# A change to a kernel

A Trainium2 kernel in raw Bass. Each change is traced through the code before it is run; then its result is given, and at the end why.

## The inputs

From the reference program:

~~~python
D_MODEL = 1024
BATCH = 1
SEQ = 512
DEPTH = 2
GRID_W = 64
CTX_LEN = 256
N_MIXERS = 2
D_FF = 4 * D_MODEL
N_MOD = 6
NORM_EPS = 1e-6
MLA_HEADS = 8
MLA_NOPE = 128
MLA_ROPE = 64
MLA_V = 128
MLA_Q_RANK = 384
MLA_KV_RANK = 256
ROPE_BASE = 10000.0
Q_BLOCK = 128
GLA_HEADS = 4
GLA_DK = D_MODEL // 2 // GLA_HEADS
GLA_DV = D_MODEL // GLA_HEADS
GLA_GATE_RANK = 16
GLA_TAU = 16.0
GLA_CHUNK = 64
N_MIXERS_2 = 4
DN_ALPHA = (2.0 * DEPTH) ** 0.25
DN_BETA = (8.0 * DEPTH) ** -0.25
LN_EPS = 1e-5
GDN_HEADS = 8
GDN_DK = D_MODEL // GDN_HEADS
GDN_DV = D_MODEL // GDN_HEADS
GDN_CONV = 4
GDN_CHUNK = 64
RET_HEADS = 4
RET_DK = D_MODEL // RET_HEADS
RET_DV = 2 * D_MODEL // RET_HEADS
RET_CHUNK = 128
RET_ROPE_BASE = 10000.0
GMLP_CHUNK = 128
GMLP_WIDTH = 2 * D_MODEL
GMLP_GROUPS = 8
SB_HEADS = 16
SB_DH = D_MODEL // SB_HEADS
SB_BLOCK = 128
FFN_HIDDEN = ((8 * D_MODEL // 3 + 255) // 256) * 256
FFN_CONV = 3
F32 = jnp.float32
_drawn_inputs = setup_inputs
def setup_inputs(seed=0):
    out = dict(first_inputs(seed))
    for name, value in second_inputs(seed + 1).items():
        if name != "x":
            out[name + "_2"] = value
    return out
def setup_inputs(seed=0):
    import zlib
    import numpy as np
    out = dict(_drawn_inputs(seed))
    spreads = {}
    factors = {'mla_g_q': 8.0,
     'mla_g_kv': 5.35,
     'gla_b_gate': 3.069,
     'gla_g_o': 51.139,
     'cond_b_2': 34.928,
     'ada_b_2': 4.539,
     'ffn_conv_b_2': 8.0,
     'gdn_norm_w_2': 21.352}
    for name, (base, spread) in spreads.items():
        noise = np.random.default_rng([zlib.crc32(name.encode()), seed]).standard_normal(out[name].shape)
        drawn = base * np.exp(spread * noise) if base else spread * noise
        out[name] = jnp.asarray(drawn.astype(out[name].dtype))
    for name, factor in factors.items():
        out[name] = (out[name] * factor).astype(out[name].dtype)
    return out
~~~

## The kernel

This version passes the check below. Parts that the changes do not touch are left out, as marked.

~~~python
import numpy as np
import concourse.bass as bass
from concourse import mybir
from contextlib import ExitStack
ACT = mybir.ActivationFunctionType
ALU = mybir.AluOpType
F32 = mybir.dt.float32
F32R = mybir.dt.float32r
U32 = mybir.dt.uint32
XY = mybir.AxisListType.XY
P = 128
D = 1024
DB = D // P
CTX, SEQ = 256, 512
T = CTX + SEQ
HALF = T // 2
# ... lines 17 to 20 left out
MLA_H, NOPE, ROPE, Q_RANK, KV_RANK = 8, 128, 64, 384, 256
GLA_H, GLA_DV, GATE_RANK = 4, 256, 16
# ... lines 23 to 26 left out
LT = SEQ // P
LEVELS = [1, 2, 4, 8, 16, 32, 64]
VEC = {}
# ... lines 30 to 42 left out
STAGES = [
# ... lines 44 to 60 stand in the diff
GROUP0, UNIT0, GROUPS, UNITS, SPLIT0 = {}, {}, {}, {}, {}
_g = _u = _w = 0
for _s, _n, _gi, _ui in STAGES:
# ... lines 64 to 67 left out
    assert _gi % 2 == 0 and _ui % 2 == 0
# ... lines 69 to 75 stand in the diff
MOD_IT = MOD_CHUNKS // 4
MOD_PIECES = (MOD_IT * DB, MOD_IT * DB, DB)
# ... lines 78 to 84 left out
FIRST_USES = (FIRST_PIECES + FIRST_LOOP * (MLA_H // 2)) // FIRST_SLOTS
# ... lines 86 to 98 left out
        self.eng, self.sem, self.n, self.it, self.per, self.local = eng, sem, 0, None, 0, 0
    def did(self, ins):
        ins.then_inc(self.sem, 1)
        if self.it is None:
            self.n += 1
        else:
            self.local += 1
    def settle(self):
        v = self.n if self.it is None else self.it * self.per + (self.n + self.local)
        self.eng.wait_ge(self.sem, v)
    def enter(self, it, per):
        self.it, self.per, self.local = it, per, 0
    def leave(self, iterations):
        assert self.local == self.per, (self.local, self.per)
        self.n, self.it = self.n + iterations * self.per, None
def first_and_second_block(nc, A, out):
    ctx = ExitStack()
    with ctx:
        def sb(name, shape, dt=F32):
            return ctx.enter_context(nc.sbuf_tensor(name, shape, dt))
        def sem(name):
            return ctx.enter_context(nc.semaphore(name))
        def overlay(name, words, shape):
            with ExitStack() as below:
                if words:
                    below.enter_context(nc.sbuf_tensor(name + "_below", [P, words], F32))
                return below.enter_context(nc.sbuf_tensor(name, shape, F32R))
# ... lines 126 to 128 left out
        ident, ones = base_tab[:, 0:P], base_tab[:, P:2 * P]
        tab = sb("tab", [P, 2048])
# ... lines 131 to 134 left out
        ln_col = sb("ln_col", [P, 3, 2, DB])
# ... lines 136 to 146 stand in the diff
            def first(name, shape, dt=F32):
                return plain.enter_context(nc.sbuf_tensor(name, shape, dt))
            hT = first("hT", [P, DB, T])
# ... lines 150 to 160 left out
        x_lo = sb("x_lo", [P, DB, T], F32R)
        hid_hi, hid_lo = sb("hid_hi", [P, DB, T], F32R), sb("hid_lo", [P, DB, T], F32R)
        x_hi = sb("x_hi", [P, DB, T], F32R)
# ... lines 164 to 168 left out
        sc = ctx.enter_context(nc.psum_tensor("sc", [P, 2, 2, 512], F32))
        at = [0]
        def carve(*shape):
            n = int(np.prod(shape))
            a = arena[:, at[0]:at[0] + n]
            at[0] += n
            assert at[0] <= FFB * T, at[0]
            if len(shape) == 1:
                return a
            names = " ".join(f"a{i}" for i in range(len(shape)))
            return a.rearrange(f"p ({names}) -> p {names}", **{f"a{i}": s for i, s in enumerate(shape)})
# ... lines 180 to 182 left out
        at[0] = 0
        o_tok = carve(LT, D)
        at[0] = 0
# ... lines 186 to 188 left out
        at[0] = 0
        y_mla = carve(DB, T)
        at[0] = 0
        y_gla = carve(DB, SEQ)
        at[0] = 0
        hid2 = carve(HIDB, SEQ)
        at[0] = 2 * HIDB * SEQ
# ... lines 196 to 198 left out
        at[0] = 0
# ... lines 200 to 213 left out
        first_acc = carve(2, 2, MOD_N)
# ... lines 215 to 241 stand in the diff
        d_cp = carve(2, 2, SEQ + 3)
# ... lines 243 to 262 left out
        at[0] = D_OUT_AT
        d_out = carve(GDN_H, SEQ)
        at[0] = 0
# ... lines 266 to 283 left out
        keep64, tri_fb = tab[:, 0:T], tab[:, T:T + 2 * P]
# ... lines 285 to 290 left out
        gate1_in, ab_in = sem("gate1_in"), sem("ab_in")
        tab_in, rtab_in = sem("tab_in"), sem("rtab_in")
        gate2_in = sem("gate2_in")
# ... lines 294 to 303 left out
        acc_ready = sem("acc_ready")
# ... lines 305 to 324 left out
        p_max, p_exp, p_ready = sem("p_max"), sem("p_exp"), sem("p_ready")
# ... lines 326 to 331 stand in the diff
        d_rows, d_cols, d_ga, d_gc = sem("d_rows"), sem("d_cols"), sem("d_ga"), sem("d_gc")
# ... lines 333 to 344 left out
        def unit(stage, j):
            return acc[:, (UNIT0[stage] + j) % 2]
        def flat(a):
            return a.rearrange("p a n -> p (a n)")
        def halves(a):
            return a.rearrange("p (h n) -> p h n", h=2)
        def chunks(a):
            return a.rearrange("p e (c n) -> p (e c) n", n=P)
        def loaded(eng, stage, it, j):
            g = GROUP0[stage] + j
            eng.wait_ge(w_loaded[g % 2], 16 * (g // 2 + 1) + it * (8 * GROUPS[stage]))
# ... lines 356 to 361 stand in the diff
            return a.rearrange("p (a n) -> p a n", a=2)
        def x_hole(k):
            return x_hi_holes[:, :, k * T:k * T + CTX]
        def x_parts(n, k):
# ... lines 366 to 371 stand in the diff
            if stage == "mla_out":
                return [(h, HALF, x_lo[:, k, t], attn_lo[:, k, t]) for h, t in ((0, slice(0, HALF)), (1, slice(HALF, T)))]
            if stage == "ret_out":
                hi = x_lo[:, k, CTX:T] if k < DB else x_hi_seq[:, k - DB, :]
                return [(0, SEQ, hi, wide_lo[:, k, :])]
            return [(0, SEQ, x_lo[:, k, CTX:T], {"gla_out": g_out_lo, "gdn_out": d_out_lo}[stage][:, k, :])]
        def finished(eng, stage, it, j):
            eng.wait_ge(acc_ready, UNIT0[stage] + j + 1 + it * UNITS[stage])
        def emptied(eng, stage, it, j):
            u = UNIT0[stage] + j
            eng.wait_ge(acc_free[u % 2], u // 2 + 1 + it * (UNITS[stage] // 2))
        def claim(eng, stage, it, j):
            u = UNIT0[stage] + j
            if u >= 2:
                eng.wait_ge(acc_free[u % 2], u // 2 + it * (UNITS[stage] // 2))
        def free(ins, stage, j):
            ins.then_inc(acc_free[(UNIT0[stage] + j) % 2], 1)
        def squared(name, b):
            return sq[:, min(b, 1)] if name in ADDED else sq[:, (NORMS[name][1] + b) % 2]
        def col(name, i):
            t, r, _ = VEC[name]
            return cols[:, t, r + i:r + i + 1]
# ... lines 394 to 396 left out
        def dyncol(name, i):
            t, r, _ = VEC[name]
            return cols[:, t, bass.ds(i + r, 1)]
        def level_unit(l):
            return 8 if l < 4 else 10
        def level(l, e, it, heads=12):
# ... lines 403 to 405 left out
        def piece(phase, it, p, by=1):
# ... lines 407 to 411 left out
        def loop_piece(it, p, by=1):
            return by * ((FIRST_PIECES + p) // FIRST_SLOTS + 1) + it * (by * FIRST_LOOP // FIRST_SLOTS)
        rows = lambda a: a.rearrange("(r p) -> r p", p=P)
# ... lines 415 to 430 left out
        def _(sp):
# ... lines 432 to 456 left out
            def mlp(i):
                w1, w2 = blocks(A["mlp_w1"][i]), blocks(A["mlp_w2"][i])
                with sp.Fori(0, 4) as it:
                    for g in range(8):
                        if g < 4:
                            load(f"mlp{i}", it, g, w1[:, :, bass.ds(it * D + g * 256, 256)], DB, 256)
                        else:
# ... lines 464 to 471 stand in the diff
            uq, ukv = blocks(A["mla_w_uq"][0]), blocks(A["mla_w_ukv"][0])
            with sp.Fori(0, MLA_H // 2) as it:
                s = slot_free("mla_pair", it, 0)
                dst = wring[s][:, 0:3 * 384].rearrange("p (k n) -> p k n", k=3)
                for e in range(2):
                    n, r = e * NOPE, 2 * NOPE + e * ROPE
                    sp.dma_start(dst[:, :, n:n + NOPE], uq[:, :, bass.ds(it * 384 + e * (NOPE + ROPE), NOPE)]).then_inc(
                        uq_in if e else w_loaded[s], 16)
                    sp.dma_start(dst[:, :, r:r + ROPE], uq[:, :, bass.ds(it * 384 + (e * (NOPE + ROPE) + NOPE), ROPE)]).then_inc(uq_in, 16)
                load("mla_pair", it, 1, ukv[:, :, bass.ds(it * 512, 512)], 2, 512)
# ... lines 482 to 491 stand in the diff
                load("gla_head", it, 3, gr[:, :, bass.ds(it * GLA_DV, GLA_DV)], DB, GLA_DV)
            in_columns("gla_out", A["gla_w_o"][0], 256, DB)
            sp.wait_ge(g_done, GLA_H + 1)
# ... lines 495 to 562 left out
        def _(pe):
            def group(stage, it, j, k, n):
                s = loaded(pe, stage, it, j)
                begun[0] = True
                return wring[s][:, 0:k * n].rearrange("p (k n) -> p k n", k=k)
            begun = [False]
            def mm(o, lhsT, rhs, start, stop):
                ins = pe.matmul(o, lhsT, rhs, start=start, stop=stop)
                if begun[0]:
                    ins.then_inc(w_used, 1)
                    begun[0] = False
                return ins
# ... lines 575 to 577 left out
            def linear(u, w, m, x, n, nk, rows=P, at=0, after=None):
                for k in range(nk):
                    block_ready(k, after)
                    if n == T:
                        for h in range(2):
                            last = mm(u[at:at + rows, h, 0:HALF], w[:, k, m:m + rows],
                                      x(k)[:, h * HALF:(h + 1) * HALF], k == 0, k == nk - 1)
                    else:
                        last = mm(u[at:at + rows, 0, 0:n], w[:, k, m:m + rows], x(k), k == 0, k == nk - 1)
                return last
            def square_sum(name, n, blocks=None):
                _, b0, nb = NORMS[name]
                for b in blocks or range(nb):
# ... lines 591 to 596 left out
# ... lines 597 to 609 stand in the diff
            def mean_sum(stage, i):
# ... lines 611 to 613 left out
                pe.matmul(sc[:, 0, 1, :], ones, xT[:, DB - 1, CTX:T], start=False, stop=True).then_inc(n_mean, 1)
            seq_h = lambda k: hT[:, k, CTX:T]
# ... lines 616 to 765 left out
            def split_group(stage, it, j, k, n):
                g = GROUP0[stage] + j
                pe.wait_ge(w_split, half_group(stage, it, j, 0))
                begun[0] = True
# ... lines 770 to 780 stand in the diff
# ... lines 781 to 810 left out
            def input_split(k, before):
                pe.wait_ge(x_split, before + k + 1)
            def mlp(i, n):
# ... lines 814 to 818 left out
                with pe.Fori(0, 4) as it:
                    w = split_group(S, it, 0, DB, 256)
                    for v in range(2):
# ... lines 822 to 828 stand in the diff
# ... lines 829 to 844 left out
# ... lines 845 to 885 stand in the diff
                                            g_kE[:, d, t * P:(t + 1) * P], ident)
# ... lines 887 to 897 left out
                for d in range(2):
# ... lines 899 to 901 left out
                    for i, t in enumerate(order[d]):
# ... lines 903 to 905 left out
                        last = pe.matmul(u[:, (i % 4) // 2, (i % 2) * 256:(i % 2) * 256 + 256],
# ... lines 907 to 917 stand in the diff
                    for t in range(LT):
# ... lines 919 to 922 left out
                        pe.matmul(o, g_v[:, 2 + t, v], g_AT[:, 1, tok], start=False, stop=False)
# ... lines 924 to 933 stand in the diff
            added_sum("y1m", SEQ)
            pe.wait_ge(ab_in, 48)
            for j in range(2):
                claim(pe, "gdn_gate", 0, j)
                linear(unit("gdn_gate", j), w_ab, 8 * j, seq_h, SEQ, DB, rows=GDN_H,
                       after=32 if j == 0 else None).then_inc(acc_ready, 1)
# ... lines 940 to 971 left out
                def gate_columns(r, ks):
                    for k in ks:
                        last = mm(sc[:, 1, r, :], w[:, k, r * P:(r + 1) * P], seq_h(k), k == 0, k == DB - 1)
                    if DB - 1 in ks:
                        last.then_inc(z_ready, 1)
# ... lines 977 to 1084 left out
            def ffn(i):
                up = f"ffn{i}_up"
                with pe.Fori(0, HIDB // 2) as it:
                    for j in range(2):
                        w = split_group(up, it, j, DB, 256)
# ... lines 1090 to 1096 stand in the diff
                                    last = split_product(unit(up, 0)[:, b:b + 1], w, b * P, k, hole_parts(k), k == 0, k == DB - 1)
# ... lines 1098 to 1130 left out
            with pe.Fori(0, RET_H) as it:
                def columns_of(j, u, first=False):
# ... lines 1133 to 1135 left out
                    for b, k in turn:
# ... lines 1137 to 1143 stand in the diff
                columns_of(1, 1)
# ... lines 1145 to 1207 left out
        def _(act):
# ... lines 1209 to 1236 left out
            def affine(l, q, n, mul0, split=False):
                for b in range(DB):
                    act.wait_ge(n_mul, mul0 + b + 1)
                    if n == T:
                        f(hT[:, b, 0:CTX], hT[:, b, 0:CTX], ACT.Identity, scale=dcol[:, l, q, b, 1:2],
                          bias=mod[:, l, 24 * (q // 2) + b, 1:2])
                    f(hT[:, b, CTX:T], hT[:, b, CTX:T], ACT.Identity, scale=dcol[:, l, q, b, 0:1],
                      bias=mod[:, l, 24 * (q // 2) + b, 0:1]).then_inc(h_ready, 1)
                    if split:
                        high_input(n, b, mul0)
# ... lines 1247 to 1270 left out
            def const(dst, src, s):
                act.dma_start(dst, src).then_inc(s, 16)
# ... lines 1273 to 1299 left out
            with act.Fori(0, MLA_H // 2) as it:
# ... lines 1301 to 1309 left out
                for n in range(2 * QT):
# ... lines 1311 to 1320 left out
                    f(prob[:, n % 2, 0:w], prob[:, n % 2, 0:w], ACT.Copy, scale=small[:, n % 2, 3:4]).then_inc(p_ready, 1)
# ... lines 1322 to 1328 stand in the diff
            def down_highs(stage):
# ... lines 1330 to 1380 left out
            affine(0, 2, T, 8, True)
# ... lines 1382 to 1429 stand in the diff
            high_weights("gla_out", 0, 1)
# ... lines 1431 to 1515 left out
            def layer_norm(name, x0):
                squares(name, x_seq, SEQ, lambda b: act.wait_ge(n_cent, x0 - 32 + b + 1))
                deviation(name, SEQ, D, 1)
# ... lines 1519 to 1603 left out
        def _(dve):
            st = Steps(dve, dve_step)
            tt, ts, stt, cp = dve.tensor_tensor, dve.tensor_scalar, dve.scalar_tensor_tensor, dve.tensor_copy
            MUL, ADD, SUB, MIN, MAX = ALU.mult, ALU.add, ALU.subtract, ALU.min, ALU.max
# ... lines 1608 to 1624 left out
            def normed(name, n, x0=None):
                deviation_of(name)
                over_deviation(hT, n, x0)
# ... lines 1628 to 1829 left out
            def out_y(stage, n, y, name):
                for j in range(8):
# ... lines 1832 to 1839 left out
                    if j >= 2:
# ... lines 1841 to 1847 stand in the diff
                    tt(w_lo[s][:, c], wring[s][:, c], w_hi[s][:, c].bitcast(F32), SUB).then_inc(w_split, 1)
            def low_input(n, b, x0, holes=False):
                dve.wait_ge(x_high, x0 + b + 1)
                if holes:
                    tt(in_two(x_lo[:, b, CTX:T]), in_two(hT[:, b, CTX:T]), x_hole(b).bitcast(F32), SUB).then_inc(x_split, 1)
                    return
                hi = x_hi[:, b, :] if n == T else x_hi_seq[:, b, :]
                tt(x_lo[:, b, T - n:T], hT[:, b, T - n:T], hi.bitcast(F32), SUB).then_inc(x_split, 1)
# ... lines 1856 to 1894 left out
            dve.memset(y_mlp[:, :, :], 0.0)
# ... lines 1896 to 1921 stand in the diff
                    st.did(dve.tensor_tensor_scan(g_G, keep64, g_g, 0.0, MUL, ADD))
                    st.settle()
                    st.did(cp(g_tot[:, d, :], c64(g_G)[:, :, 63]))
                    if d == 1:
                        st.did(tt(g_g, g_G, g_g, SUB))
                        st.settle()
# ... lines 1928 to 1940 stand in the diff
                    st.settle()
# ... lines 1942 to 1948 left out
# ... lines 1949 to 1959 stand in the diff
# ... lines 1960 to 1970 left out
                        else:
                            st.did(ins)
                            if d == 0 and i == 0:
# ... lines 1974 to 1988 stand in the diff
            out_y("gla_out", SEQ, y_gla, "y1")
# ... lines 1990 to 1996 stand in the diff
# ... lines 1997 to 2003 left out
            dve.wait_ge(tab_in, 48)
            dve.tensor_tensor_scan(d_row[:, 1, :], keep128[0:GDN_H, :], rstd[0:GDN_H, 0:SEQ], 0.0, MUL, ADD).then_inc(d_rows, 1)
# ... lines 2006 to 2198 left out
            def layer_norm(name, i, x0=None, holes=False):
                dve.wait_ge(n_mean, i + 1)
                for b in range(DB):
                    stt(xT[:, b, CTX:T], sc[:, 0, 1, :], -1.0 / D, xT[:, b, CTX:T], MUL, ADD).then_inc(n_cent, 1)
                deviation_of(name)
                over_deviation(xT, SEQ, x0, holes)
            def ffn(i):
                up = f"ffn{i}_up"
                def pair(it, last):
# ... lines 2208 to 2236 left out
                    tt(wide_lo[:, bass.ds(it * 2, 2), :], h, hid2_hi[:, bass.ds(it * 2, 2), :].bitcast(F32), SUB).then_inc(h2_split, 1)
# ... lines 2238 to 2243 left out
            out_lows("gdn_out", [d_out[:, b, :] for b in range(GDN_H)])
# ... lines 2245 to 2256 stand in the diff
            tcos, tsin = r_tab[:, 0, :], r_tab[:, 1, :]
            S = "ret_head"
            def ret_head(it, final):
# ... lines 2260 to 2312 left out
            out_lows("ret_out", [r_out[:, b, :] for b in range(2 * DB)])
# ... lines 2314 to 2320 stand in the diff
            layer_norm("ln1f", 3)
            for t in range(LT):
                dve.wait_ge(o_turned, t + 1)
                cp(o_tok[:, t, :], flat(sc[:, t % 2])).then_inc(o_moved, 1)
# ... lines 2325 to 2346 left out
    last = np.zeros((P, P), f)
# ... lines 2348 to 2372 left out
    arrays, A = {}, {}
    for name, a in given.items():
        arrays[f"in_{name}"] = a
        A[name] = nc.dram_tensor(f"in_{name}", a.shape, _mybir.dt.from_np(a.dtype), kind="ExternalInput").ap()
# ... lines 2377 to 2380 left out
~~~

## The check

Each version is built for the chip and then run in the instruction-level simulator with its race detector on. The run must end, and the outputs must be finite and agree with the reference within bounds. A version can fail by a data race, a semaphore race, a deadlock, NaN or inf, wrong values, a read of memory that it has not written, or a refusal by the build. The simulator fills memory that was never written with NaN and refuses most reads of bytes that still belong to an earlier tile.

## Change 1, to the kernel above

~~~diff
--- before.py
+++ after.py
@@ -44,17 +44,18 @@
     ("ada", 1, 4, 0),
     ("mla_in", 1, 2, 6), ("mla_rope", 1, 0, 2), ("mla_pair", 4, 2, 34), ("mla_out", 1, 4, 8),
     ("mlp0", 4, 8, 16),
-    ("gla_gate", 1, 0, 2), ("gla_head", 4, 4, 16), ("gla_out", 1, 4, 8),
+    ("gla_head", 4, 4, 16), ("gla_out", 1, 4, 8),
     ("mlp1", 4, 8, 16),
     ("gdn_gate", 1, 2, 2), ("gdn_pair", 4, 4, 28), ("gdn_out", 1, 4, 8),
     ("ffn0_up", 11, 2, 2), ("ffn0_down", 4, 4, 2),
     ("ret_head", 4, 6, 12), ("ret_out", 1, 8, 8),
     ("ffn1_up", 11, 2, 2), ("ffn1_down", 4, 4, 2),
 ]
-SPLIT = ("mla_out", "mlp0", "gla_out", "mlp1", "gdn_out", "ffn0_up", "ffn0_down", "ret_head", "ret_out",
+SPLIT = ("mla_out", "mlp0", "gla_head", "gla_out", "mlp1", "gdn_out", "ffn0_up", "ffn0_down", "ret_head", "ret_out",
          "ffn1_up", "ffn1_down")
 HALF_COLS = {s: 1024 for s in SPLIT}
 HALF_COLS["ffn0_down"] = HALF_COLS["ffn1_down"] = HIDB * P // 4
+HALF_COLS["gla_head", 0] = HALF_COLS["gla_head", 1] = DB * P // 2
 OUT0, _o = {}, 0
 for _s, _n in (("mla_out", DB), ("gla_out", DB), ("gdn_out", DB), ("ret_out", 2 * DB)):
     OUT0[_s], _o = _o, _o + _n
@@ -69,7 +70,9 @@
     if _s == "gdn_pair":
         _g -= 2
 ATTN_AT, G_OUT_AT, D_OUT_AT = 18 * T + 2048, 20288, 20240
-HOLE = 14072
+HOLE = 13688
+GATE_AT = 32
+GATES = GATE_AT + GATE_RANK
 MOD_SLOTS = (3, 3, 4)
 MOD_N = 512
 MOD_CHUNKS = 6 * D // MOD_N
@@ -136,11 +139,12 @@
         eps = sb("eps", [P, 2])
         sq = sb("sq", [P, 2, T])
         rstd = sb("rstd", [P, T])
-        gate1 = sb("gate1", [P, DB, 2, GATE_RANK])
-        gate2 = sb("gate2", [GATE_RANK, 2, P])
+        gate2 = sb("gate2", [GATE_AT + GATE_RANK, P])
         w_ab = sb("w_ab", [P, DB, 16])
         a_dt = sb("a_dt", [GDN_H, 3])
+        gate1_lo, gate1_hi = (overlay(f"gate1_{n}", i * DB * GATES, [P, DB, GATES]) for i, n in enumerate(("lo", "hi")))
         rows_or_mod = sb("rows_or_mod", [P, 2, SEQ])
+        gate1 = rows_or_mod.rearrange("p a n -> p (a n)")[:, 0:DB * GATES].rearrange("p (k r) -> p k r", k=DB)
         d_row = rows_or_mod[0:GDN_H]
         d_col = sb("d_col", [P, 5, LT, GDN_H])
         with ExitStack() as plain:
@@ -215,27 +219,33 @@
         first_slot = carve(MOD_N)
         small = d_col[:, 0, 0, :].rearrange("p (a n) -> p a n", a=2)
         at[0] = 0
-        hgate = carve(2, T)
+        hgate = carve(T)
+        at_q = at[0]
         g_q = carve(SEQ)
         g_k = carve(T)
         g_v = carve(QT, GLA_DV)
-        g_r = carve(2, SEQ)
         g_z = carve(2, T)
-        g_l = carve(T)
-        g_o = g_z[:, :, 0:SEQ]
+        g_qS = g_z[:, :, 0:SEQ]
+        at_S = at[0]
         g_g = carve(T)
         g_G = carve(T)
+        at[0] = at_q
+        g_kEt = carve(2, 5 * P)
+        at[0] = at_S
+        g_S = carve(2, 5, GLA_DV)
+        g_qt = carve(2, SEQ)
+        g_kt = carve(2, SEQ)
+        g_ke = carve(2, T)
+        g_AT = carve(2, SEQ)
+        assert at[0] == 2 * DB * T
+        at[0] = 3 * DB * T
+        g_kE = carve(2, T)
         g_tot = carve(2, 12)
         g_et = carve(2, 12)
         g_dec = carve(2, QT)
-        g_qt = carve(2, SEQ)
-        g_kt = carve(2, SEQ)
-        g_ke = carve(2, T)
-        g_qS = carve(2, SEQ)
-        g_kE = carve(2, T)
-        g_kEt = carve(2, 5 * P)
-        g_AT = carve(2, SEQ)
-        g_S = carve(2, 5, GLA_DV)
+        assert at[0] <= G_OUT_AT
+        g_r = rows_or_mod[:, :, :]
+        g_o = tab[:, 1024:2048].rearrange("p (a n) -> p a n", a=2)
         at[0] = G_OUT_AT
         g_out = carve(DB, SEQ)
         at[0] = 0
@@ -326,6 +336,8 @@
         p_inv = sem("p_inv")
         relu_free = sem("relu_free")
         gl_ready, gG_ready, gE_ready = sem("gl_ready"), sem("gG_ready"), sem("gE_ready")
+        gate1_high, gate1_split = sem("gate1_high"), sem("gate1_split")
+        g1_ready, g1_moved = sem("g1_ready"), sem("g1_moved")
         gk_ready, gsq_ready = sem("gk_ready"), sem("gsq_ready")
         gr_ready, gss_ready, gdev_ready = sem("gr_ready"), sem("gss_ready"), sem("gdev_ready")
         g_done = sem("g_done")
@@ -356,6 +368,8 @@
             return g % 2
         def half_group(stage, it, j, h):
             return 2 * (SPLIT0[stage] + j) + h + 1 + it * (2 * GROUPS[stage])
+        def half_cols(stage, j):
+            return HALF_COLS.get((stage, j), HALF_COLS[stage])
         def parts(s, k, n):
             return [w[s][:, 0:k * n].rearrange("p (k n) -> p k n", k=k) for w in (w_hi, w_lo)]
         def in_two(a):
@@ -366,6 +380,8 @@
             if n == T:
                 return [(h, HALF, x_hi[:, k, t], x_lo[:, k, t]) for h, t in ((0, slice(0, HALF)), (1, slice(HALF, T)))]
             return [(0, n, x_hi_seq[:, k, :], x_lo[:, k, CTX:T])]
+        def seq_parts(k):
+            return [(0, SEQ, x_hi[:, k, CTX:T], x_lo[:, k, CTX:T])]
         def hole_parts(k):
             return [(0, SEQ, x_hole(k), x_lo[:, k, CTX:T])]
         def out_parts(stage, k):
@@ -464,8 +480,6 @@
                             load(f"mlp{i}", it, g, w2[:, bass.ds(it * DB, DB), (g - 4) * 256:(g - 3) * 256], DB, 256)
             load("mla_in", 0, 0, blocks(A["mla_w_dq"][0]), DB, Q_RANK)
             load("mla_in", 0, 1, blocks(A["mla_w_dkv"][0]), DB, KV_RANK + ROPE)
-            for d in range(2):
-                sp.dma_start(gate1[:, :, d, :], A["gla_w_gate1"][0, d].rearrange("(k p) r -> p k r", p=P)).then_inc(gate1_in, 16)
             sp.dma_start(w_ab[:, :, :], A["gdn_w_in_2"][:, 4 * D:4 * D + 16].rearrange("(k p) n -> p k n", p=P)).then_inc(ab_in, 16)
             sp.dma_start(a_dt[:, 0:1], A["gdn_a_log_2"].rearrange("(h a) -> h a", a=1)).then_inc(ab_in, 16)
             sp.dma_start(a_dt[:, 1:2], A["gdn_dt_bias_2"].rearrange("(h a) -> h a", a=1)).then_inc(ab_in, 16)
@@ -482,10 +496,11 @@
             in_columns("mla_out", A["mla_w_o"][0], 256, DB)
             mlp(0)
             gq, gk, gv, gr = (blocks(A[n][0]) for n in ("gla_w_q", "gla_w_k", "gla_w_v", "gla_w_r"))
-            w2 = A["gla_w_gate2"][0].rearrange("d r n -> r d n")
+            w2 = A["gla_w_gate2"][0]
             with sp.Fori(0, GLA_H) as it:
-                sp.wait_ge(acc_ready, UNIT0["gla_head"] - UNITS["gla_head"] + 2 + it * UNITS["gla_head"])
-                sp.dma_start(gate2[:, :, :], w2[:, :, bass.ds(it * P, P)]).then_inc(gate2_in, 16)
+                sp.wait_ge(acc_ready, UNIT0["gla_head"] - UNITS["gla_head"] + 4 + it * UNITS["gla_head"])
+                for d in range(2):
+                    sp.dma_start(gate2[d * GATE_AT:d * GATE_AT + GATE_RANK, :], w2[d][:, bass.ds(it * P, P)]).then_inc(gate2_in, 16)
                 load("gla_head", it, 0, gq[:, :, bass.ds(it * P, P)], DB, P)
                 load("gla_head", it, 1, gk[:, :, bass.ds(it * P, P)], DB, P)
                 load("gla_head", it, 2, gv[:, :, bass.ds(it * GLA_DV, GLA_DV)], DB, GLA_DV)
@@ -597,13 +612,14 @@
                     else:
                         last = pe.matmul(sc[:, 0, 0, 0:n], ones, s[:, 0:n], start=b == 0, stop=b == nb - 1)
                     last.then_inc(n_used, 1)
-            def added_sum(name, n):
+            def added_sum(name, n, begins=False):
                 _, b0, nb = NORMS[name]
                 for i, (done, count) in enumerate(((n_used, b0 + nb - 1), (n_sq, b0 + nb))):
                     pe.wait_ge(done, count)
                     if n == T:
                         for h in range(2):
-                            last = pe.matmul(sc[:, 0, h, 0:HALF], ones, sq[:, i, h * HALF:(h + 1) * HALF], start=i == 0, stop=i == 1)
+                            begun[0], begins = begins, False
+                            last = mm(sc[:, 0, h, 0:HALF], ones, sq[:, i, h * HALF:(h + 1) * HALF], i == 0, i == 1)
                     else:
                         last = pe.matmul(sc[:, 0, 0, 0:n], ones, sq[:, i, 0:n], start=i == 0, stop=i == 1)
                 last.then_inc(n_used, 1)
@@ -770,11 +786,11 @@
                 return parts(g % 2, k, n)
             def second_half(stage, it, j):
                 pe.wait_ge(w_split, half_group(stage, it, j, 1))
-            def split_product(u, w, m, k, x, start, stop):
+            def split_product(u, w, m, k, x, start, stop, rows=P):
                 for h, n, hi, lo in x:
                     for i, (a, b) in enumerate(((0, hi), (0, lo), (1, hi))):
-                        o = u[:, h, 0:n] if len(b.shape) == 2 else in_two(u[:, h, 0:n])
-                        last = mm(o, w[a][:, k, m:m + P], b, start and i == 0, stop and i == 2)
+                        o = u[0:rows, h, 0:n] if len(b.shape) == 2 else in_two(u[:, h, 0:n])
+                        last = mm(o, w[a][:, k, m:m + rows], b, start and i == 0, stop and i == 2)
                 return last
             def turns(nk):
                 together = [(v, k) for k in range(nk - 2) for v in range(2)]
@@ -822,7 +838,7 @@
                         claim(pe, S, it, v)
                     for v, k in turns(DB):
                         if v == 0:
-                            input_split(k, DB * i)
+                            input_split(k, 2 * DB * i)
                             if k == DB // 2:
                                 second_half(S, it, 0)
                         last = split_product(unit(S, v), w, v * P, k, x_parts(n, k), k == 0, k == DB - 1)
@@ -845,41 +861,76 @@
             square_sum("h0m", T)
             pe.wait_ge(mod_ready, 2)
             mlp(0, T)
-            added_sum("y0m", T)
+            added_sum("y0m", T, True)
             square_sum("h1", T)
-            pe.wait_ge(gate1_in, 16 * 2)
-            for d in range(2):
-                claim(pe, "gla_gate", 0, d)
-                linear(unit("gla_gate", d), gate1[:, :, d, :], 0, all_h, T, DB,
-                       rows=GATE_RANK, after=16 if d == 0 else None).then_inc(acc_ready, 1)
-            emptied(pe, "gla_gate", 0, 1)
             S = "gla_head"
-            with pe.Fori(0, GLA_H) as it:
-                pe.wait_ge(gate2_in, it * 16 + 16)
+            order = ([0, 1, 2, 3, 4], [1, 0, 5, 4, 3])
+            def head_sum(done):
+                pe.wait_ge(gsq_ready, done)
+                for b in range(2):
+                    last = pe.matmul(sc[:, 1, 0, :], ones, sq[:, b, 0:SEQ], start=b == 0, stop=b == 1)
+                last.then_inc(gss_ready, 1)
+            def gla_head(it, first):
+                if first:
+                    for j in range(2):
+                        claim(pe, S, it, j)
+                    pe.wait_ge(gate1_split, 1)
+                    w = [split_group(S, it, j, DB, P) for j in range(2)]
+                    begun[0] = False
+                    for k in range(DB):
+                        input_split(k, DB)
+                        last = split_product(sc[:, 0], (gate1_hi, gate1_lo), 0, k, x_parts(T, k), k == 0, k == DB - 1, GATES)
+                        if k == DB - 1:
+                            last.then_inc(g1_ready, 1)
+                        for j, x in enumerate((seq_parts(k), x_parts(T, k))):
+                            if k == DB // 2:
+                                second_half(S, it, j)
+                            begun[0] = begun[0] or (j == 1 and k == DB - 1)
+                            last = split_product(unit(S, j), w[j], 0, k, x, k == 0, k == DB - 1)
+                            if k == DB - 1:
+                                last.then_inc(acc_ready, 1)
+                else:
+                    for j in range(2):
+                        w = split_group(S, it, j, DB, P)
+                        claim(pe, S, it, j)
+                        for k in range(DB):
+                            if k == DB // 2:
+                                second_half(S, it, j)
+                            last = split_product(unit(S, j), w, 0, k, x_parts(T, k) if j else seq_parts(k), k == 0, k == DB - 1)
+                        last.then_inc(acc_ready, 1)
+                    head_sum(it * 1)
+                if first:
+                    pe.wait_ge(g1_moved, 1)
+                pe.wait_ge(gate2_in, it * 32 + 32)
                 for d in range(2):
-                    claim(pe, S, it, d)
+                    claim(pe, S, it, 2 + d)
+                    rows = slice(d * GATE_AT, d * GATE_AT + GATE_RANK)
                     for h in range(2):
-                        last = pe.matmul(unit(S, d)[:, h, 0:HALF], gate2[:, d, :],
-                                         hgate[0:GATE_RANK, d, h * HALF:(h + 1) * HALF], start=True, stop=True)
+                        last = pe.matmul(unit(S, 2 + d)[:, h, 0:HALF], gate2[rows, :],
+                                         hgate[rows, h * HALF:(h + 1) * HALF], start=True, stop=True)
                     last.then_inc(acc_ready, 1)
-                w = group(S, it, 0, DB, P)
-                claim(pe, S, it, 2)
-                linear(unit(S, 2), w, 0, seq_h, SEQ, DB).then_inc(acc_ready, 1)
-                w = group(S, it, 1, DB, P)
-                claim(pe, S, it, 3)
-                linear(unit(S, 3), w, 0, all_h, T, DB).then_inc(acc_ready, 1)
-                w = group(S, it, 2, DB, GLA_DV)
+                w = split_group(S, it, 2, DB, GLA_DV)
                 for j in range(3):
                     claim(pe, S, it, 4 + j)
                     for i in range(2):
-                        t = 2 * j + i
+                        t = slice((2 * j + i) * P, (2 * j + i + 1) * P)
                         for k in range(DB):
-                            last = mm(unit(S, 4 + j)[:, i, 0:GLA_DV], hT[:, k, t * P:(t + 1) * P], w[:, k, :],
-                                      k == 0, k == DB - 1)
+                            if j == i == 0 and k == DB // 2:
+                                second_half(S, it, 2)
+                            hi, lo = x_hi[:, k, t], x_lo[:, k, t]
+                            for n, (x, a) in enumerate(((hi, 0), (lo, 0), (hi, 1))):
+                                last = mm(unit(S, 4 + j)[:, i, 0:GLA_DV], x, w[a][:, k, :], k == n == 0, k == DB - 1 and n == 2)
                     last.then_inc(acc_ready, 1)
-                order = ([0, 1, 2, 3, 4], [1, 0, 5, 4, 3])
+                w = split_group(S, it, 3, DB, GLA_DV)
+                def gate_columns(b):
+                    for k in range(DB):
+                        if b == 0 and k == DB // 2:
+                            second_half(S, it, 3)
+                        last = split_product(sc[:, 0, b:b + 1], w, b * P, k, seq_parts(k), k == 0, k == DB - 1)
+                    return last
+                gate_columns(0)
+                pe.wait_ge(gk_ready, it * 2 + 2)
                 for d in range(2):
-                    pe.wait_ge(gk_ready, it * 2 + d + 1)
                     claim(pe, S, it, 7 + d)
                     for i, t in enumerate(order[d]):
                         last = pe.transpose(flat(unit(S, 7 + d))[:, i * P:(i + 1) * P],
@@ -907,11 +958,7 @@
                                          g_kEt[:, d, i * P:(i + 1) * P], g_v[:, t, :], start=True, stop=True)
                         if i in (3, 4):
                             last.then_inc(acc_ready, 1)
-                w = group(S, it, 3, DB, GLA_DV)
-                for b in range(2):
-                    for k in range(DB):
-                        last = mm(sc[:, 0, b, :], w[:, k, b * P:(b + 1) * P], seq_h(k), k == 0, k == DB - 1)
-                last.then_inc(gr_ready, 1)
+                gate_columns(1).then_inc(gr_ready, 1)
                 emptied(pe, S, it, 13)
                 for b in range(2):
                     claim(pe, S, it, 14 + b)
@@ -924,10 +971,10 @@
                         pe.matmul(o, g_S[:, 0, 1 + t, v], g_qS[:, 0, tok], start=False, stop=False)
                         last = pe.matmul(o, g_S[:, 1, 4 - t, v], g_qS[:, 1, tok], start=False, stop=True)
                     last.then_inc(acc_ready, 1)
-                pe.wait_ge(gsq_ready, it * 1 + 1)
-                for b in range(2):
-                    last = pe.matmul(sc[:, 1, 0, :], ones, sq[:, b, 0:SEQ], start=b == 0, stop=b == 1)
-                last.then_inc(gss_ready, 1)
+            gla_head(0, True)
+            with pe.Fori(1, GLA_H) as it:
+                gla_head(it, False)
+            head_sum(GLA_H)
             out_proj("gla_out", DB, 2, ("y1", SEQ))
             square_sum("h1m", SEQ)
             mlp(1, SEQ)
@@ -1090,7 +1137,7 @@
                         claim(pe, up, it, j)
                         if j == 0:
                             for k in range(DB):
-                                input_split(k, DB * (2 + 2 * i))
+                                input_split(k, DB * (3 + 2 * i))
                                 if k == DB // 2:
                                     second_half(up, it, 0)
                                 for b in range(2):
@@ -1137,7 +1184,7 @@
                         if b == 0 and k == DB // 2:
                             second_half(S, it, j)
                         if first and b == 0:
-                            input_split(k, DB * 3)
+                            input_split(k, DB * 4)
                         last = split_product(unit(S, u)[:, b:b + 1], w, b * P, k, x_parts(SEQ, k), k == 0, k == DB - 1)
                     last.then_inc(acc_ready, 1)
                 columns_of(0, 0, True)
@@ -1322,7 +1369,7 @@
                 turned(2 * QT - 1)
             def high_weights(stage, it, j):
                 s = loaded(act, stage, it, j)
-                n = HALF_COLS[stage]
+                n = half_cols(stage, j)
                 for h in range(2):
                     c = slice(h * n, (h + 1) * n)
                     f(w_hi[s][:, c], wring[s][:, c], ACT.Copy).then_inc(w_high, 1)
@@ -1382,48 +1429,72 @@
             mlp(0, T)
             squares("y0m", lambda b: y_mlp[:, b, :], T, lambda b: emptied(act, "mlp0", 3, 8 + b))
             act.wait_ge(mod_summed, 1 + MOD_CHUNKS)
+            for d in range(2):
+                const(gate1[:, :, d * GATE_AT:d * GATE_AT + GATE_RANK], A["gla_w_gate1"][0, d].rearrange("(k p) r -> p k r", p=P), gate1_in)
+            const(tab[:, 0:1024], A["tab_gla"], tab_in)
             deviation("y0m", T, D)
-            const(tab[:, 0:1024], A["tab_gla"], tab_in)
+            for j in range(2):
+                high_weights("gla_head", 0, j)
+            act.wait_ge(gate1_in, 32)
+            f(gate1_hi[:, :, :], gate1, ACT.Copy).then_inc(gate1_high, 1)
             squares("h1", x_all, T, x_at(8))
             deviation("h1", T, D)
             act.wait_ge(mod_ready, 3)
-            affine(1, 0, T, 16)
+            affine(1, 0, T, 16, True)
             S = "gla_head"
-            with act.Fori(0, GLA_H) as it:
-                st.enter(it, 5)
+            def head_deviation(done):
+                act.wait_ge(gss_ready, done)
+                st.did(f(rstd[:, 0:SEQ], sc[:, 1, 0, :], ACT.Ln, scale=1.0 / GLA_DV, bias=eps[:, 0:1]))
+                st.settle()
+                f(rstd[:, 0:SEQ], rstd[:, 0:SEQ], ACT.Exp, scale=-0.5).then_inc(gdev_ready, 1)
+            def gla_head(it, first, final):
+                finished(act, S, it, 0)
+                free(f(g_q, unit(S, 0)[:, 0, :], ACT.Copy, scale=P ** -0.5), S, 0)
+                high_weights(S, it, 2)
+                finished(act, S, it, 1)
+                free(f(halves(g_k), unit(S, 1)[:, :, 0:HALF], ACT.Copy), S, 1)
+                if not first:
+                    head_deviation(it * 1)
                 for d in range(2):
-                    emptied(act, S, it, d)
-                    st.did(f(g_l, g_z[:, d, :], ACT.Abs))
+                    l = g_ke[:, d, :]
+                    emptied(act, S, it, 2 + d)
+                    st.did(f(l, g_z[:, d, :], ACT.Abs))
                     st.settle()
-                    st.did(f(g_l, g_l, ACT.Exp, scale=-1.0))
+                    st.did(f(l, l, ACT.Exp, scale=-1.0))
                     st.settle()
-                    f(g_l, g_l, ACT.Ln, bias=1.0).then_inc(gl_ready, 1)
-                    finished(act, S, it, 2 + d)
-                    if d == 0:
-                        free(f(g_q, unit(S, 2)[:, 0, :], ACT.Copy, scale=P ** -0.5), S, 2)
-                    else:
-                        free(f(halves(g_k), unit(S, 3)[:, :, 0:HALF], ACT.Copy), S, 3)
+                    f(l, l, ACT.Ln, bias=1.0).then_inc(gl_ready, 1)
+                for d in range(2):
                     act.wait_ge(gG_ready, it * 2 + d + 1)
                     f(g_qt[:, d, :], g_G[:, CTX:T], ACT.Exp, scale=1 / 16)
                     f(g_kt[:, d, :], g_G[:, CTX:T], ACT.Exp, scale=-1 / 16)
                     f(g_ke[:, d, :], g_z[:, d, :], ACT.Exp, scale=1 / 16)
                     f(g_et[:, d, :], g_tot[:, d, :], ACT.Exp, scale=1 / 16).then_inc(gE_ready, 1)
+                    if d == 0:
+                        high_weights(S, it, 3)
                 for d in range(2):
                     finished(act, S, it, 7 + d)
                     free(f(g_kEt[:, d, :], flat(unit(S, 7 + d))[:, 0:5 * P], ACT.Copy), S, 7 + d)
+                if not final:
+                    high_weights(S, it + 1, 0)
                 functions(SILU)
                 act.wait_ge(g_done, it * 1 + 1)
                 act.wait_ge(gr_ready, it * 1 + 1)
                 f(g_r, sc[:, 0], ACT.Silu)
                 functions(LN_EXP)
+                if not final:
+                    high_weights(S, it + 1, 1)
                 emptied(act, S, it, 14)
                 emptied(act, S, it, 15)
                 f(sq[:, :, 0:SEQ], g_o, ACT.Square).then_inc(gsq_ready, 1)
-                act.wait_ge(gss_ready, it * 1 + 1)
-                st.did(f(rstd[:, 0:SEQ], sc[:, 1, 0, :], ACT.Ln, scale=1.0 / GLA_DV, bias=eps[:, 0:1]))
-                st.settle()
-                f(rstd[:, 0:SEQ], rstd[:, 0:SEQ], ACT.Exp, scale=-0.5).then_inc(gdev_ready, 1)
-            st.leave(GLA_H)
+            per = 5
+            gla_head(0, True, False)
+            st.n -= per
+            with act.Fori(1, GLA_H - 1) as it:
+                st.enter(it, per)
+                gla_head(it, False, False)
+            st.leave(GLA_H - 1)
+            gla_head(GLA_H - 1, False, True)
+            head_deviation(GLA_H)
             act.wait_ge(g_done, GLA_H + 1)
             high_weights("gla_out", 0, 0)
             out_highs("gla_out", [g_out[:, b, :] for b in range(DB)])
@@ -1841,7 +1912,7 @@
                         add_square(name, j - 1, n)
             def split_weights(stage, it, j):
                 s = (GROUP0[stage] + j) % 2
-                n = HALF_COLS[stage]
+                n = half_cols(stage, j)
                 for h in range(2):
                     c = slice(h * n, (h + 1) * n)
                     dve.wait_ge(w_high, half_group(stage, it, j, h))
@@ -1896,26 +1967,39 @@
             split_weights("mlp0", 0, 0)
             normed("h0m", T, 0)
             mlp(0, T)
+            for j in range(2):
+                split_weights("gla_head", 0, j)
+            dve.wait_ge(gate1_high, 1)
+            tt(gate1_lo[:, :, :], gate1, gate1_hi[:, :, :].bitcast(F32), SUB).then_inc(gate1_split, 1)
             residual("y0m", T, 0, 3, y_mlp)
-            normed("h1", T)
-            for d in range(2):
-                finished(dve, "gla_gate", 0, d)
-                free(cp(halves(hgate[0:GATE_RANK, d, :]), unit("gla_gate", d)[0:GATE_RANK, :, 0:HALF]), "gla_gate", d)
+            normed("h1", T, DB)
             dve.memset(g_AT[:, :, :], 0.0).then_inc(g_done, 1)
             dve.wait_ge(g_done, 1)
             dve.wait_ge(tab_in, 32)
             S = "gla_head"
             c64 = lambda a: a.rearrange("p (c n) -> p c n", n=64)
-            with dve.Fori(0, GLA_H) as it:
-                st.enter(it, 18)
-                dve.wait_ge(g_done, it * 1 + 1)
+            tri = tri_fb.bitcast(U32).rearrange("p (d n) -> p d n", d=2).unsqueeze(2).to_broadcast([P, 2, LT, P])
+            order = ([0, 1, 2, 3, 4], [1, 0, 5, 4, 3])
+            def head_out(h2, done):
+                dve.wait_ge(gdev_ready, done)
+                for b in range(2):
+                    st.did(stt(g_o[:, b, :], g_o[:, b, :], col("gla_g_o", b), rstd[:, 0:SEQ], MUL, MUL))
+                st.settle()
+                tt(g_out[:, h2, :], g_o, g_r, MUL).then_inc(g_done, 1)
+            def gla_head(it, first, final):
+                split_weights(S, it, 2)
                 for d in range(2):
-                    finished(dve, S, it, d)
-                    free(ts(halves(g_z[:, d, :]), unit(S, d)[:, :, 0:HALF], dyncol("gla_b_gate", it * 1 + 4 * d), None, ADD), S, d)
+                    finished(dve, S, it, 2 + d)
+                    free(ts(halves(g_z[:, d, :]), unit(S, 2 + d)[:, :, 0:HALF], dyncol("gla_b_gate", it * 1 + 4 * d), None, ADD), S, 2 + d)
+                if not first:
+                    head_out(slice(2 * GLA_H - 4, 2 * GLA_H - 2) if final else bass.ds(it * 2 - 2, 2), it * 1)
+                def values(j):
+                    finished(dve, S, it, 4 + j)
+                    free(cp(g_v[:, 2 * j:2 * j + 2, :], unit(S, 4 + j)[:, :, 0:GLA_DV]), S, 4 + j)
                 for d in range(2):
-                    emptied(dve, S, it, d)
+                    emptied(dve, S, it, 2 + d)
                     dve.wait_ge(gl_ready, it * 2 + d + 1)
-                    st.did(stt(g_g, g_z[:, d, :], 0.0, g_l, MIN, SUB))
+                    st.did(stt(g_g, g_z[:, d, :], 0.0, g_ke[:, d, :], MIN, SUB))
                     st.settle()
                     if d == 1:
                         dve.wait_ge(gE_ready, it * 2 + 1)
@@ -1928,13 +2012,13 @@
                         st.did(tt(c64(g_G), g_tot[:, 1, :].unsqueeze(2).to_broadcast([P, 12, 64]), c64(g_g), SUB))
                     st.settle()
                     tt(c64(g_z[:, d, :]), g_tot[:, d, :].unsqueeze(2).to_broadcast([P, 12, 64]), c64(g_G), SUB).then_inc(gG_ready, 1)
-                def values(j):
-                    finished(dve, S, it, 4 + j)
-                    free(cp(g_v[:, 2 * j:2 * j + 2, :], unit(S, 4 + j)[:, :, 0:GLA_DV]), S, 4 + j)
+                    if d == 0:
+                        values(0)
+                split_weights(S, it, 3)
                 for d in range(2):
                     dve.wait_ge(gE_ready, it * 2 + d + 1)
-                    emptied(dve, S, it, 2)
-                    emptied(dve, S, it, 3)
+                    emptied(dve, S, it, 0)
+                    emptied(dve, S, it, 1)
                     tt(g_qt[:, d, :], g_qt[:, d, :], g_q, MUL)
                     tt(g_kt[:, d, :], g_kt[:, d, :], g_k[:, CTX:T], MUL)
                     st.did(tt(g_ke[:, d, :], g_ke[:, d, :], g_k, MUL))
@@ -1949,11 +2033,8 @@
                     tt(k4[:, :, near], e4[:, :, near], et[:, :, far].unsqueeze(2).to_broadcast([P, QT, 64]), MUL)
                     tt(g_dec[:, d, :], et[:, :, 0], et[:, :, 1], MUL).then_inc(gk_ready, 1)
                     if d == 0:
-                        values(0)
-                values(1)
+                        values(1)
                 values(2)
-                tri = tri_fb.bitcast(U32).rearrange("p (d n) -> p d n", d=2).unsqueeze(2).to_broadcast([P, 2, LT, P])
-                order = ([0, 1, 2, 3, 4], [1, 0, 5, 4, 3])
                 for d in range(2):
                     for i, t in enumerate(order[d]):
                         if i in (0, 4):
@@ -1974,15 +2055,25 @@
                                 free(dve.copy_predicated(g_AT.rearrange("p d (t n) -> p d t n", n=P), tri,
                                                          unit(S, 9).rearrange("p d (t n) -> p d t n", n=P)), S, 9)
                             st.settle()
+                if not final:
+                    split_weights(S, it + 1, 0)
+                dve.wait_ge(g_done, it * 1 + 1)
                 for b in range(2):
                     finished(dve, S, it, 14 + b)
                     free(cp(g_o[:, b, :], unit(S, 14 + b)[:, 0, :]), S, 14 + b)
-                dve.wait_ge(gdev_ready, it * 1 + 1)
-                for b in range(2):
-                    st.did(stt(g_o[:, b, :], g_o[:, b, :], col("gla_g_o", b), rstd[:, 0:SEQ], MUL, MUL))
-                st.settle()
-                tt(g_out[:, bass.ds(it * 2, 2), :], g_o, g_r, MUL).then_inc(g_done, 1)
-            st.leave(GLA_H)
+                if not final:
+                    split_weights(S, it + 1, 1)
+            dve.wait_ge(g1_ready, 1)
+            cp(halves(hgate[0:GATES]), sc[0:GATES, 0, :, 0:HALF]).then_inc(g1_moved, 1)
+            per = 18
+            gla_head(0, True, False)
+            st.n -= per
+            with dve.Fori(1, GLA_H - 1) as it:
+                st.enter(it, per)
+                gla_head(it, False, False)
+            st.leave(GLA_H - 1)
+            gla_head(GLA_H - 1, False, True)
+            head_out(slice(2 * GLA_H - 2, 2 * GLA_H), GLA_H)
             split_weights("gla_out", 0, 0)
             out_lows("gla_out", [g_out[:, b, :] for b in range(DB)])
             split_weights("gla_out", 0, 1)
@@ -1990,7 +2081,7 @@
             residual("y1", SEQ, 1, 1, y_gla)
             dve.memset(y_mlp[:, :, 0:SEQ], 0.0)
             split_weights("mlp1", 0, 0)
-            normed("h1m", SEQ, DB)
+            normed("h1m", SEQ, DB * 2)
             mlp(1, SEQ)
             residual("y1m", SEQ, 1, 3, y_mlp[:, :, 0:SEQ])
             finished(dve, "gdn_gate", 0, 0)
@@ -2245,12 +2336,12 @@
             split_weights("gdn_out", 0, 1)
             add_residual("gdn_out", 2, 1, False, 32)
             split_weights("ffn0_up", 0, 0)
-            layer_norm("ln0", 0, DB * 2, True)
+            layer_norm("ln0", 0, DB * 3, True)
             dve.memset(gpad[:, :, 0:2], 0.0).then_inc(f_conv, 1)
             ffn(0)
             add_residual("ffn0_down", 2, 3, True, 40, 2)
             split_weights("ret_head", 0, 0)
-            layer_norm("ln0f", 1, DB * 3)
+            layer_norm("ln0f", 1, DB * 4)
             dve.memset(r_tmp[:, :, 0:1], 0.0).then_inc(r_done, 1)
             dve.wait_ge(r_done, 1)
             dve.wait_ge(rtab_in, 16)
@@ -2314,7 +2405,7 @@
             split_weights("ret_out", 0, 1)
             add_residual("ret_out", 3, 1, False, 48)
             split_weights("ffn1_up", 0, 0)
-            layer_norm("ln1", 2, DB * 4, True)
+            layer_norm("ln1", 2, DB * 5, True)
             dve.memset(gpad[:, :, 0:2], 0.0).then_inc(f_conv, 1)
             ffn(1)
             add_residual("ffn1_down", 3, 3, True, 56)
~~~

### Trace

1. Diff, in order.
 - Tables: `gla_gate` goes (0 groups, 2 units); `gla_head` joins `SPLIT`, with half sizes 512 for its groups 0 and 1. `HOLE` drops by 384. `GATE_AT`=32, `GATES`=48.
 - SBUF: `gate1` is laid over `rows_or_mod`; `gate2` becomes [48, 128]; overlays `gate1_lo`/`gate1_hi` are added.
 - Arena: GLA tiles are re-packed. `g_kEt` lies over `g_q`/`g_k`, `g_S` over `g_g`/`g_G`, `g_qS` over `g_z`; `g_r` moves to `rows_or_mod`, `g_o` to `tab`.
 - New semaphores `gate1_high`, `gate1_split`, `g1_ready`, `g1_moved`; `half_cols`, `seq_parts`.
 - SP: gate1 loads leave; gate2 becomes two DMAs per head.
 - PE: `added_sum(..., begins)`, `rows`, `gla_head(it, first)`, moved `head_sum`, `input_split` bases.
 - ACT and DVE: head 0 and head 3 are peeled, norm and output deferred by one head, weight splits added; `x0` bases.

2. SBUF. `gate1` took 8·2·16 = 256 words and `gate2` 2·128 = 256; the new `gate2` takes 128. That is 384 fewer, exactly the change in `HOLE`. `overlay` releases its space, so growth is negative.

3. Overlays: `gate1_lo` starts at word 0 and `gate1_hi` at word 384, and `rows_or_mod` (1024 words) is allocated next at the same place. `gate1` is its words 0:384, so `gate1_lo` is the same bytes as `gate1`. `tt(gate1_lo, gate1, gate1_hi, SUB)` is in place with the same pattern, and waits `gate1_high`. That closes.

4. Who writes columns 16..31 of `gate1`? The two DMAs write 0:16 and 32:48 only, and `f(gate1_hi[:, :, :], gate1, ACT.Copy)` reads all 48. Those bytes come from the modulation stage's use of `rows_or_mod`, whose writer is left out. Its shape is [P, 2, 512] with `MOD_N`=512, and ACT waits `mod_summed, 1 + MOD_CHUNKS` first. If written, they are finite and reach only rows 16..31 of `hgate`, which no matmul takes (`rows` is 0:16 or 32:48). Nothing printed shows a hole.

5. Arena arithmetic: `hgate` 0..768; `g_q` ..1280; `g_k` ..2048; `g_v` ..3584; `g_z` ..5120; `g_g` ..5888; `g_G` ..6656. `g_kEt` 768..2048 covers `g_q`+`g_k` exactly. `g_S` 5120..7680; `g_qt` ..8704; `g_kt` ..9728; `g_ke` ..11264; `g_AT` ..12288 = 2·8·768, so that assert holds. From 18432: `g_kE` ..19968, then 24, 24 and 12 words: 20028 ≤ 20288. The skipped 6144 words match the size of `x_hi`; the base of the arena is left out.

6. `g_kEt` over `g_q`/`g_k`: can ACT overwrite them while DVE still multiplies? ACT waits `finished(7+d)`; the PE transposes follow `pe.wait_ge(gk_ready, it * 2 + 2)`, after both directions' DVE reads. The wait was raised for this. Next head's `g_q` write waits for unit 0, issued after the matmuls reading `g_kEt`; the Trainium skill (TensorE) says matmuls complete in program order. Closed.

7. `g_S` over `g_g`/`g_G`: ACT's reads of `g_G` end before `gE_ready`, and DVE waits both directions before writing `g_S`. PE's reads end by units 14 and 15, which DVE waits for before the next head. `g_qS` over `g_z`: written per d after `gE_ready` of that d; same closing. `l = g_ke[:, d, :]`: DVE's `stt(g_g, ...)` reads it before `gG_ready`, and ACT writes the exponent after that wait.

8. `Steps` counts. DVE: the first head lacks the two `st.did` of `head_out`, so 16. `st.n -= 18`; at it=1 settle gives 18 + n0 − 2 + local = n0+16+local, correct. `leave(3)` gives n0 − 2 + 54 = n0+52 = 16+18+18, correct. ACT: 4 in the first head, then 5: n0 − 1 + 15 = 14 = 4+5+5. Loops run it=1,2; head 3 is peeled.

9. Weight ring. Does group 1 of head 0 load before PE waits for both? In printed code `w_used` rises at a group's first matmul. `added_sum("y0m", T, True)` gives group 0's increment on its first `mm`, after all of mlp0's matmuls; the next loop trip sets `begun[0]` False. `begun[0] = False` then cancels the marks of `split_group`. Group 1's increment comes at j=1, k=7, on the first of six matmuls, after group 0's last. One increment per group, as before.

10. Split halves: groups 0,1 hold 8·128 = 1024 columns in halves of 512, k=0..3 first; groups 2,3 hold 2048 in halves of 1024. `second_half` is at k=4 each time. Order is 0,1,2,3,0',1' on both ACT and DVE.

11. Is there a wait cycle at the head's end? ACT's `high_weights(S, it + 1, 1)` needs that load, hence PE's first matmul of the next group 0, hence `claim` of unit 0, hence DVE's free of unit 14. DVE frees 14 and 15 after `split_weights(S, it + 1, 0)` and before the split of 1. No cycle. Then ACT squares `g_o`, PE's `head_sum(it+1)` follows unit 1, `head_deviation` follows. In mid head, unit 6 needs unit 4 freed: `values(0)` sits in the first loop, before `split_weights(S, it, 3)`. Unit 7 needs `values(1)`, unit 8 `values(2)`; both precede DVE's wait on transposes.

12. PSUM `sc[:, 0]`. Head 0's gate product starts after `x_split` ≥ 9, past ACT's read for the h1 deviation. `gate_columns(0)` follows `g1_moved`. In later heads it needs split group 3, and ACT raises `w_high` for it after the previous Silu read. The two b parts are separate banks. `sc[:, 1, 0]`: the next `head_sum` waits `gsq_ready`, after ACT's Ln read.

13. Row tiles: d=0 takes partitions 0:16, d=1 32:48. The skill's PSUM page warns of different row tiles in one bank; units 2 and 3 are different `acc` buffers, so different banks. Start partitions 0 and 32 are legal positions.

14. `gate2`: SP waits UNIT0 − 16 + 4 + 16·it, which is unit 3 of head it−1 done. PE waits 32·it+32 for two DMAs: the full count.

15. `g_r`: Silu of head it waits `g_done` ≥ it+1, so `head_out(it-1)` is done. `g_o` in `tab[:, 1024:2048]` is beside `keep64` (0:768) and the triangle (768:1024). The later table load is left out; the printed ACT stream places `g_done ≥ 5` ahead of what follows GLA. `rstd` is overwritten a head after that same `g_done` wait.

16. `x_split` bases: 0, 8 (h1), 16 (mlp1 `2*DB*1`), 24 (ffn0), 32 (ret), 40 (ffn1 `DB*5`); the DVE `x0` values agree.

17. The riskiest accesses are `g_kEt` over `g_q`/`g_k`, closed by `pe.wait_ge(gk_ready, it * 2 + 2)`, and the shifted `w_used` mark, closed by the arithmetic of step 9. The residue is the stale columns of step 4 and the unseen arena base. No fault follows from the printed lines, so the forecast is a pass.

Verdict before the run: it passes the check (chance of passing: 82 in 100).

### Result

The version passed the check. It also gave the right result on a Trainium2 chip.

## Why change 1 passed

A near version deadlocked:

~~~text
DeadlockException: Deadlock detected!
simulate(): machine quiescent with 55 timeline(s) still parked — deadlock:
  core 0 I-11353: parked on SemWait { wait: SyncWait { sync_type: semaphore, id: 114, ant_name: Some("w_high"), wait_mode: sem_ge_imm, wait_value: Some(75), wait_reg: None }, receive_overhead_ns: 7 }
  core 0 I-217: parked on SemWait { wait: SyncWait { sync_type: semaphore, id: 125, ant_name: Some("w_used"), wait_mode: sem_ge_reg, wait_value: None, wait_reg: Some("SP_tmp_214") }, receive_overhead_ns: 0 }
[cut]
~~~

From that version to this one:

~~~diff
--- before.py
+++ after.py
@@ -613,5 +613,5 @@
                         last = pe.matmul(sc[:, 0, 0, 0:n], ones, s[:, 0:n], start=b == 0, stop=b == nb - 1)
                     last.then_inc(n_used, 1)
-            def added_sum(name, n):
+            def added_sum(name, n, begins=False):
                 _, b0, nb = NORMS[name]
                 for i, (done, count) in enumerate(((n_used, b0 + nb - 1), (n_sq, b0 + nb))):
@@ -619,5 +619,6 @@
                     if n == T:
                         for h in range(2):
-                            last = pe.matmul(sc[:, 0, h, 0:HALF], ones, sq[:, i, h * HALF:(h + 1) * HALF], start=i == 0, stop=i == 1)
+                            begun[0], begins = begins, False
+                            last = mm(sc[:, 0, h, 0:HALF], ones, sq[:, i, h * HALF:(h + 1) * HALF], i == 0, i == 1)
                     else:
                         last = pe.matmul(sc[:, 0, 0, 0:n], ones, sq[:, i, 0:n], start=i == 0, stop=i == 1)
@@ -861,5 +862,5 @@
             pe.wait_ge(mod_ready, 2)
             mlp(0, T)
-            added_sum("y0m", T)
+            added_sum("y0m", T, True)
             square_sum("h1", T)
             S = "gla_head"
@@ -876,4 +877,5 @@
                     pe.wait_ge(gate1_split, 1)
                     w = [split_group(S, it, j, DB, P) for j in range(2)]
+                    begun[0] = False
                     for k in range(DB):
                         input_split(k, DB)
~~~

The tightest place is head 0's opening in PE's `gla_head(it, first)`. `split_group` is called for groups 0 and 1 before any product, and each call waits on `w_split`. The ring has two slots, so group 1's load needs the `w_used` mark that says its slot's last reader is done. `added_sum("y0m", T, True)` posts that mark on its first `mm`, behind all of mlp0's matmuls in PE order; `begun[0] = False` then keeps the gate product from posting it again.

The near version lacks these lines. Its mark for group 0 could come only from the first gate product, which stands behind the wait for group 1's split. Load 1 therefore waits for the mark, split 1 for load 1, and the mark for split 1.

The message fits. `mla_out` has 4 split groups and mlp0 has 32, so `gla_head` group 1, first half, is 2·(36+1)+0+1 = 75, the parked `w_high` value. I-11353 is likely DVE's `split_weights`, and I-217, parked on `w_used` through `SP_tmp_214`, likely the slot wait before the load; `slot_free` is left out. The deciding rule comes from the code: a group's mark must not stand behind a wait that needs the next load.

The trace in hindsight. The forecast was right. Step 9 decided it: it asked whether group 1 loads before PE waits for both groups, and closed that with the mark in `added_sum` and the cancelled flag, one increment per group. It did not write out the cycle that would exist without the mark. Recounted: the carve ends 12288 and 20028, the DVE count 16+18+18 = 52, the ACT count 14, and the split bases 16, 24, 32, 40. Step 4 rested on an unseen writer of `rows_or_mod` and step 5 on the unseen arena base; the pass shows no read of unwritten bytes in the first and no wrong values from the second, and the chip run gave the right result.

To carry over. When a stage on a two-slot ring starts waiting for two split groups before its first product, check that the increment which lets the second group load is posted ahead of those waits, and exactly once.
